# A change to a kernel

A Trainium2 kernel in Tile for eight cores. Each change is traced through the code before it is run; then its result is given, and at the end why.

## The inputs

From the reference program:

~~~python
D_MODEL = 1024
BATCH = 1
SEQ = 128
DEPTH = 1
DEC_BATCH = 1
DEC_SEQ = 256
PAST_LEN = 128
GRID_W = 64
FOURIER_WIDTH = D_MODEL
N_FOURIER_GROUPS = 8
FOURIER_GROUP_DIM = FOURIER_WIDTH // N_FOURIER_GROUPS
N_RET_HEADS = D_MODEL // 256
RET_HEAD_DIM = 128
RET_WIDTH = N_RET_HEADS * RET_HEAD_DIM
CHUNK = 128
IN_WIDTH = FOURIER_WIDTH + 4 * RET_WIDTH + 2 * D_MODEL
N_EXPERTS = 64
N_EXPERT_GROUPS = 8
TOPK_GROUPS = 4
TOP_K = 8
EXPERT_DIM = 256
SHARED_DIM = 256
ROUTED_SCALE = 2.5
ROPE_BASE = 10000.0
EPS = 1e-6
kernel_name = 'hybrid_fnet_retention_moe_diffusion_step'
_drawn_inputs = setup_float32
def setup_float32(seed: int = 0) -> dict:
    key = jax.random.key(0)
    ks = jax.random.split(key, 32)
    f32 = jnp.float32
    n = lambda i, shape, s: jax.random.normal(ks[i], shape, f32) * s
    gam = 1.0 - 2.0 ** (-5.0 - jnp.arange(N_RET_HEADS, dtype=f32))
    decay0 = jnp.log(gam) - jnp.log1p(-gam)
    st_shape = (DEC_BATCH, DEPTH, N_RET_HEADS, RET_HEAD_DIM, RET_HEAD_DIM)
    return {
        'x_prompt': n(0, (BATCH, SEQ, D_MODEL), 1.0),
        'x_sample': n(1, (DEC_BATCH, DEC_SEQ, D_MODEL), 1.0),
        'state_ret_fwd': n(2, st_shape, 0.5),
        'state_ret_bwd': n(3, st_shape, 0.5),
        'c': n(4, (DEC_BATCH, D_MODEL), 1.0),
        'c_ctx': n(5, (D_MODEL,), 1.0),
        'w_ada': n(6, (DEPTH, D_MODEL, 6 * D_MODEL), 0.5 * D_MODEL ** -0.5),
        'b_ada': n(7, (DEPTH, 6 * D_MODEL), 0.02),
        'norm1_g': 1.0 + n(8, (DEPTH, D_MODEL), 0.01),
        'norm2_g': 1.0 + n(9, (DEPTH, D_MODEL), 0.01),
        'w_in': n(10, (DEPTH, D_MODEL, IN_WIDTH), D_MODEL ** -0.5),
        'ret_decay_fwd': decay0[None] + n(11, (DEPTH, N_RET_HEADS), 0.01),
        'ret_decay_bwd': decay0[None] + n(12, (DEPTH, N_RET_HEADS), 0.01),
        'ret_gn_g': 1.0 + n(13, (DEPTH, RET_WIDTH), 0.01),
        'w_four_out': n(14, (DEPTH, FOURIER_WIDTH, D_MODEL), FOURIER_WIDTH ** -0.5),
        'w_ret_out': n(15, (DEPTH, RET_WIDTH, D_MODEL), RET_WIDTH ** -0.5),
        'w_out': n(16, (DEPTH, D_MODEL, D_MODEL), D_MODEL ** -0.5),
        'w_router': n(17, (DEPTH, D_MODEL, N_EXPERTS), D_MODEL ** -0.5),
        'router_bias': n(18, (DEPTH, N_EXPERTS), 0.01),
        'w_exp_gate': n(19, (DEPTH, N_EXPERTS, D_MODEL, EXPERT_DIM), D_MODEL ** -0.5),
        'w_exp_up': n(20, (DEPTH, N_EXPERTS, D_MODEL, EXPERT_DIM), D_MODEL ** -0.5),
        'w_exp_down': n(21, (DEPTH, N_EXPERTS, EXPERT_DIM, D_MODEL), EXPERT_DIM ** -0.5),
        'w_shared_gate': n(22, (DEPTH, D_MODEL, SHARED_DIM), D_MODEL ** -0.5),
        'w_shared_up': n(23, (DEPTH, D_MODEL, SHARED_DIM), D_MODEL ** -0.5),
        'w_shared_down': n(24, (DEPTH, SHARED_DIM, D_MODEL), SHARED_DIM ** -0.5),
        'final_norm_g': 1.0 + n(25, (D_MODEL,), 0.01),
    }
def setup_float32(seed=0):
    import zlib
    import numpy as np
    out = dict(_drawn_inputs(seed))
    spreads = {}
    factors = {'state_ret_fwd': 5.785,
     'state_ret_bwd': 4.86,
     'norm1_g': 5.297,
     'norm2_g': 3.075,
     'ret_gn_g': 6.639,
     'final_norm_g': 5.604}
    for name, (base, spread) in spreads.items():
        noise = np.random.default_rng([zlib.crc32(name.encode()), seed]).standard_normal(out[name].shape)
        drawn = base * np.exp(spread * noise) if base else spread * noise
        out[name] = __import__('jax').numpy.asarray(drawn.astype(out[name].dtype))
    for name, factor in factors.items():
        out[name] = (out[name] * factor).astype(out[name].dtype)
    return out
def setup_inputs():
    return {k: jnp.asarray(v).astype(jnp.bfloat16) for k, v in setup_float32(0).items()}
~~~

## The kernel

This version passes the check below. Parts that the changes do not touch are left out, as marked.

~~~python
import numpy as np
import ml_dtypes
from concourse import mybir, bass
BF = mybir.dt.bfloat16
F32 = mybir.dt.float32
F32R = mybir.dt.float32r
AF = mybir.ActivationFunctionType
ALU = mybir.AluOpType
AX = mybir.AxisListType
PE8 = ("core_a", "core_b", "hbm")
PE4 = ("core_a", "core_b")
EPS = 1e-6
# ... lines 13 to 25 left out
def _tables():
    nf = 32
    inv = 10000.0 ** (-np.arange(nf, dtype=np.float64) / nf)
    r = np.repeat(np.arange(4), 64).astype(np.float64)
# ... lines 30 to 43 left out
    ident = np.eye(128)
# ... lines 45 to 48 left out
    bf = np.ascontiguousarray(np.concatenate([_bf(ident), _bf(rot.T), _bf(center), hi, lo, _bf(np.triu(np.ones((128, 128))))], 1))
    f32 = np.ascontiguousarray(np.concatenate([cosT, sinT], 1).astype(np.float32))
    return bf, f32
def kernel(tc, ins, outs):
    nc = tc.nc
    G8 = [list(range(8))]
    V, S, T, P = nc.vector, nc.scalar, nc.tensor, nc.gpsimd
    pid = nc.partition_id()
    hid_ = pid // 2
    bft, f32t = _tables()
    bft_d = nc.inline_tensor(bft, name="bf_consts")
    f32_d = nc.inline_tensor(f32t, name="f32_consts")
# ... lines 61 to 70 stand in the diff
    vec2 = tile([16, 128], BF, "vec2")
    nc.scalar.dma_start(out=vec2[0:8, :], in_=ins["c"][0].rearrange("(a b) -> a b", b=128))
    nc.scalar.dma_start(out=vec2[8:16, :], in_=ins["c_ctx"].rearrange("(a b) -> a b", b=128))
    x_sb = p1.tile([128, 3, 1024], BF, name="x_sb", tag="x_sb")
    nc.scalar.dma_start(out=x_sb[:, 0:2, :], in_=ins["x_sample"][0].rearrange("(t p) d -> p t d", p=128))
    nc.scalar.dma_start(out=x_sb[:, 2, :], in_=ins["x_prompt"][0])
    wada = ins["w_ada"][0].rearrange("(k p) n -> p k n", p=128)
    wa1 = sb.tile([128, 8, 256], BF, name="wa1", tag="wsd")
    nc.sync.dma_start(out=wa1[:], in_=wada[:, :, bass.ds(pid * 256, 256)])
    cb = tile([128, bft.shape[1]], BF, "cb")
    idi = tile([128, 128], F32, "idi")
    P.iota(idi[:], [[1, 128]], base=0, channel_multiplier=-1, allow_small_or_imprecise_dtypes=True)
    ident_t = tile([128, 128], BF, "ident")
    V.tensor_scalar(ident_t[:], idi[:], 0.0, None, ALU.is_equal)
# ... lines 85 to 101 stand in the diff
    s0 = tile([128, 2, 128], BF, "s0")
    xo = tile([48, 1024], BF, "xo")
    wa2 = sb.tile([128, 8, 512], BF, name="wa2", tag="wsg")
    wfo = tile([128, 8, 1024], BF, "wfo")
    wro = tile([128, 4, 1024], BF, "wro")
    wout = tile([128, 8, 1024], BF, "wout")
# ... lines 108 to 113 stand in the diff
        load_qkvg(2)
        nc.sync.dma_start(out=cf[:], in_=f32_d[:, :])
        nc.sync.dma_start(out=s0[:, 0, :], in_=ins["state_ret_fwd"][0, 0, 0])
        nc.sync.dma_start(out=s0[:, 1, :], in_=ins["state_ret_bwd"][0, 0, 0])
        load_qkvg(3)
        nc.sync.dma_start(out=win[:, :, 640:896], in_=wi[:, :, bass.ds(3072 + pid * 256, 256)])
        nc.sync.dma_start(out=wa2[:], in_=wada[:, :, bass.ds(2048 + pid * 512, 512)])
        nc.sync.dma_start(out=xo[0:32, :], in_=ins["x_sample"][0][bass.ds(pid * 32, 32), :])
        nc.sync.dma_start(out=xo[32:48, :], in_=ins["x_prompt"][0][bass.ds(pid * 16, 16), :])
        nc.sync.dma_start(out=wfo[:], in_=ins["w_four_out"][0].rearrange("(k p) n -> p k n", p=128))
        nc.sync.dma_start(out=wro[:], in_=ins["w_ret_out"][0].rearrange("(k p) n -> p k n", p=128))
        nc.sync.dma_start(out=wout[:], in_=ins["w_out"][0].rearrange("(k p) n -> p k n", p=128))
        nc.sync.dma_start(out=wrt[:], in_=ins["w_router"][0].rearrange("(k p) n -> p k n", p=128))
        nc.sync.dma_start(out=rbias[:], in_=ins["router_bias"][:, :].broadcast_to([48, 64]))
# ... lines 128 to 132 left out
    def load_expert(e):
        g, d = weg[e], wed[e]
        nc.sync.dma_start(out=g[:, :, 0:256], in_=ins["w_exp_gate"][0, e].rearrange("(k p) n -> p k n", p=128))
        nc.sync.dma_start(out=g[:, :, 256:512], in_=ins["w_exp_up"][0, e].rearrange("(k p) n -> p k n", p=128))
        nc.sync.dma_start(out=d[:], in_=ins["w_exp_down"][0, e].rearrange("(k p) n -> p k n", p=128))
    def hold(e):
        for t_ in (weg[e][0:1, 0, 0:1], weg[e][0:1, 0, 256:257], wed[e][0:1, 0, 0:1]):
            P.memset(t_, 0.0)
    NPRE = 2
    alloc_experts(sb, range(NPRE))
    o = 0
    def nxt(n):
        nonlocal o
        r = cb[:, o:o + n]
# ... lines 147 to 150 left out
    for _ in range(2):
        cdsd, msd, c2a, ms2a = nxt(256), nxt(128), nxt(256), nxt(256)
        TB.append(dict(cdsd=cdsd, cd=cdsd[:, 0:128], msd=msd, ce=c2a[:, 0:256:2], co=c2a[:, 1:256:2], se=ms2a[:, 0:256:2], so=ms2a[:, 1:256:2]))
    tri = nxt(128)
    cosT, sinT = cf[:, 0:256], cf[:, 256:512]
    def const(val, dt, name):
        t = tile([128, 128], dt, name)
        V.memset(t[:].bitcast(F32) if dt == F32R else t[:], val)
        return t
    onesf = const(1.0, F32, "onesf")
    ones128 = const(1.0 / 128, F32R, "ones128")
    onesd = const(1.0 / 1024, F32R, "onesd")
    def split(hi, lo, src):
        S.copy(hi, src)
# ... lines 165 to 197 stand in the diff
                    T.matmul(mp[:, j], wt[:, k, j * 128:(j + 1) * 128], scTk[:, k], start=(k == 0), stop=(k == 7))
            mlo = tile([128, nt, 2], F32, name + "lo")
# ... lines 200 to 251 stand in the diff
        P.iota(ei[:], [[-128, 2], [1, 256]], base=0, channel_multiplier=-1, allow_small_or_imprecise_dtypes=True)
        darg = tile([128, 512], F32, "darg")
        emx = tile([128, 512], F32, "emx")
        V.tensor_scalar(darg[:], ei[:], 0.0, lg[:, 0:1], ALU.max, ALU.mult)
        V.tensor_scalar(emx[:], ei[:], 0.0, lg[:, 1:2], ALU.min, ALU.mult)
        V.tensor_sub(darg[:], darg[:], emx[:])
        DT = tile([128, 512], F32, "DT")
        S.activation(DT[:], darg[:], AF.Exp, bias=lnq[:, 0:1])
        iq = tile([128, 512], F32, "iq")
        P.iota(iq[:, 0:256], [[1, 256]], base=1, channel_multiplier=0, allow_small_or_imprecise_dtypes=True)
        P.iota(iq[:, 256:512], [[-1, 256]], base=256, channel_multiplier=0, allow_small_or_imprecise_dtypes=True)
        ik = tile([128, 2], F32, "ik")
        P.iota(ik[:, 0:1], [[0, 1]], base=127, channel_multiplier=-1, allow_small_or_imprecise_dtypes=True)
        P.iota(ik[:, 1:2], [[0, 1]], base=0, channel_multiplier=1, allow_small_or_imprecise_dtypes=True)
        qw = tile([128, 2, 256], F32, "qw")
        kw = tile([128, 2], F32, "kw")
        for j in range(2):
            S.activation(qw[:, j, :], iq[:, j * 256:(j + 1) * 256], AF.Exp, bias=lnq[:, 0:1], scale=lg[:, j:j + 1])
            S.activation(kw[:, j:j + 1], ik[:, j:j + 1], AF.Exp, scale=lg[:, j:j + 1])
        modT = tile([128, 48, 2], F32, "modT")
        V.tensor_tensor(modT[:, 0:16, :], m1a, vT[:, 0:16].unsqueeze(2).broadcast_to([128, 16, 2]), ALU.add)
        A1 = tile([128, 8, 2], F32, "A1")
        V.scalar_tensor_tensor(A1[:], modT[:, 8:16, :], 1.0, vT[:, 48:56].unsqueeze(2).broadcast_to([128, 8, 2]), ALU.add, ALU.mult)
        hTh = tile([128, 8, 384], BF, "hTh")
        hTl = tile([128, 8, 384], BF, "hTl")
        hT = (hTh, hTl)
# ... lines 278 to 294 stand in the diff
            pps = [new() for _ in cols]
            if cols == [None]:
                for t in range(3):
                    for d in range(8):
                        for h in range(2):
                            T.matmul(pps[0][:, t * 128:(t + 1) * 128], hT[h][:, d, t * 128:(t + 1) * 128], win[:, d, 256:384], start=(d == 0 and h == 0), stop=(d == 7 and h == 1))
                return pps
            for d in range(8):
                for pp, col in zip(pps, cols):
                    for h in range(2):
                        T.matmul(pp[:], win[:, d, col:col + 128], hT[h][:, d, :], start=(d == 0 and h == 0), stop=(d == 7 and h == 1))
            return pps
# ... lines 307 to 311 left out
        uh = tile([128, 384], BF, "uh")
        ul = tile([128, 384], BF, "ul")
        split(uh[:], ul[:], pu[:])
        def tb(n):
            return (TB[0][n], TB[1][n])
        fh = lateb[:].rearrange("p a b -> p (a b)")[:, 3072:3840].rearrange("p (t c) -> p t c", t=3)
        fl = lateb[:].rearrange("p a b -> p (a b)")[:, 3840:4608].rearrange("p (t c) -> p t c", t=3)
        fps = []
        for t in range(3):
            fvp = new(256)
            mm3(fvp[:], (uh[:, t * 128:(t + 1) * 128], ul[:, t * 128:(t + 1) * 128]), tb("cdsd"))
            fps.append(fvp)
        fsb = late(0, 3, F32)
        S.copy(fsb[:, 0, :], fps[0][:])
        V.tensor_tensor(fsb[:, 1, :], fsb[:, 0, :], fps[1][:], ALU.subtract)
        V.tensor_tensor(fsb[:, 0, :], fsb[:, 0, :], fps[1][:], ALU.add)
        S.copy(fsb[:, 2, :], fps[2][:])
        split(fh[:], fl[:], fsb[:])
        fop = new()
        for o_, t, c_, s_ in ((fop[:, 0:128], 0, "ce", "se"), (fop[:, 128:256], 1, "co", "so"), (fop[:, 256:384], 2, "cd", "msd")):
# ... lines 332 to 339 stand in the diff
            l_ = tile([128, 384], BF, nm + "l")
            split(h_[:], l_[:], pq_[:])
            pr = new(256)
            T.matmul(pr[:], rotT, h_[:, 0:256], start=True, stop=False)
            T.matmul(pr[:], rotT, l_[:, 0:256], start=False, stop=True)
            t1 = tile([128, 256], F32, f"rope_a{j}")
            V.tensor_tensor(t1[:], pq_[:, 0:256], cosT, ALU.mult)
            t2 = tile([128, 256], F32, f"rope_b{j}")
            V.tensor_tensor(t2[:], pr[:], sinT, ALU.mult)
            V.tensor_tensor(t1[:], t1[:], t2[:], ALU.add)
            split(h_[:, 0:256], l_[:, 0:256], t1[:])
            qk.append((h_, l_))
        (qh, ql), (kh, kl) = qk
        (pv,) = projs([None])
        vh = tile([128, 3, 128], BF, "vh")
        vl = tile([128, 3, 128], BF, "vl")
        split(vh[:], vl[:], pv[:].rearrange("p (a b) -> p a b", a=3))
        pTf = late(3, 3, F32)
        for j in range(2):
            sp = new(256)
            mm3(sp[:], (kh[:, j * 128:(j + 1) * 128], kl[:, j * 128:(j + 1) * 128]), (qh[:, 0:256], ql[:, 0:256]))
            V.tensor_tensor(pTf[:, j, :], sp[:], DT[:, j * 256:(j + 1) * 256], ALU.mult)
        sp = new(128)
        mm3(sp[:], (kh[:, 256:384], kl[:, 256:384]), (qh[:, 256:384], ql[:, 256:384]))
        V.tensor_tensor(pTf[:, 2, 0:128], sp[:], DT[:, 0:128], ALU.mult)
        pTh = lateb[:].rearrange("p a b -> p (a b)")[:, 4608:5376].rearrange("p (t c) -> p t c", t=3)
        pTl = lateb[:].rearrange("p a b -> p (a b)")[:, 5376:6144].rearrange("p (t c) -> p t c", t=3)
        split(pTh[:, 0:2], pTl[:, 0:2], pTf[:, 0:2])
        split(pTh[:, 2, 0:128], pTl[:, 2, 0:128], pTf[:, 2, 0:128])
        crs = tile([128, 2, 256], F32, "crs")
        for j in range(2):
            cr = new(256)
            T.matmul(cr[:], s0[:, j, :], qh[:, 0:256], start=True, stop=False)
            T.matmul(cr[:], s0[:, j, :], ql[:, 0:256], start=False, stop=True)
            V.tensor_tensor(crs[:, j, :], cr[:], qw[:, j, :], ALU.mult)
        V.tensor_tensor(crs[:, 0, :], crs[:, 0, :], crs[:, 1, :], ALU.add)
        op = new()
        for j in range(2):
            mm3(op[:, 0:256], (vh[:, j, :], vl[:, j, :]), (pTh[:, j, :], pTl[:, j, :]), j == 0, j == 1)
        mm3(op[:, 256:384], (vh[:, 2, :], vl[:, 2, :]), (pTh[:, 2, 0:128], pTl[:, 2, 0:128]))
        of = tile([128, 384], F32, "of")
        V.tensor_tensor(of[:, 0:256], op[:, 0:256], crs[:, 0, :], ALU.add)
        S.copy(of[:, 256:384], op[:, 256:384])
        oh = tile([128, 384], BF, "oh")
        ol = tile([128, 384], BF, "ol")
        split(oh[:], ol[:], of[:])
        ocp = new()
        T.matmul(ocp[:], center, oh[:], start=True, stop=False)
# ... lines 388 to 407 stand in the diff
        ktw = tile([128, 2, 128], BF, "ktw")
        ktf = tile([128, 128], F32, "ktwl")
        V.tensor_copy(ktf[:], ktp[:, 0])
        V.tensor_tensor(ktf[:], ktf[:], ktp[:, 1], ALU.add)
        for j in range(2):
            V.tensor_scalar(ktw[:, j, :], ktf[:], kw[:, j:j + 1], None, ALU.mult)
        stp = new(256)
        for j in range(2):
# ... lines 416 to 424 stand in the diff
                P.memset(t_, 0.0)
            for e in range(NPRE):
                hold(e)
            cc.wait_inc(cc.sems[0], inc, acquire=[rx[:]])
        nc.sync.dma_start(out=wsg[:, :, 0:256], in_=ins["w_shared_gate"][0].rearrange("(k p) n -> p k n", p=128))
        nc.sync.dma_start(out=wsg[:, :, 256:512], in_=ins["w_shared_up"][0].rearrange("(k p) n -> p k n", p=128))
# ... lines 431 to 448 stand in the diff
                return pool.tile(shape, dt, name=name, tag=SHARE[name])
            return p3.tile(shape, dt, name=name)
        xop = pt([128, 8, 48], BF, "tr", 2)
        for d in range(8):
# ... lines 453 to 459 stand in the diff
                s_ = src[:, :, c:c + 1].broadcast_to([128, 8, b - a])
                if g is None:
                    P.tensor_copy(t[:, :, a:b], s_)
# ... lines 463 to 468 stand in the diff
        g2e = expand("g2e", modT[:, 40:48, :])
        fo = pt([128, 8, 48], F32, "mm", 6)
        ro = pt([128, 8, 48], F32, "mm", 6)
        fx = tile([128, 2, 8, 48], BF, "fx")
        split(fx[:, 0], fx[:, 1], rx[:, :, 0:48])
        rr = tile([128, 2, 4, 48], BF, "rr")
        split(rr[:, 0], rr[:, 1], rx[:, 0:8:2, 48:96])
        for d in range(8):
            for k in range(8):
                for h in range(2):
                    T.matmul(fo[:, d, :], wfo[:, k, d * 128:(d + 1) * 128], fx[:, h, k, :], start=(k == 0 and h == 0), stop=(k == 7 and h == 1))
        for d in range(8):
            for k in range(4):
                for h in range(2):
                    T.matmul(ro[:, d, :], wro[:, k, d * 128:(d + 1) * 128], rr[:, h, k, :], start=(k == 0 and h == 0), stop=(k == 3 and h == 1))
# ... lines 484 to 491 stand in the diff
        mx = pt([128, 8, 48], F32, "mm", 6)
        for d in range(8):
            for k in range(8):
                for h in range(2):
                    T.matmul(mx[:, d, :], wout[:, k, d * 128:(d + 1) * 128], mgb[:, h, k, :], start=(k == 0 and h == 0), stop=(k == 7 and h == 1))
        x1 = tile([128, 8, 48], F32, "x1")
        V.tensor_tensor(x1[:], mx[:], g1e[:], ALU.mult)
# ... lines 499 to 509 stand in the diff
        h2T = tile([128, 8, 48], BF, "h2T")
        V.tensor_tensor(h2f[:], h2f[:], sh2e[:], ALU.add)
        h2l = tile([128, 8, 48], BF, "h2l")
        split(h2T[:], h2l[:], h2f[:])
        lgp = pt([48, 64], F32, "mm", 6)
        for d in range(8):
# ... lines 516 to 524 stand in the diff
        for g in range(8):
            V.max(m8[:, g, :], bi[:, g * 8:(g + 1) * 8])
        gs = tile([48, 8], F32, "gs")
        V.tensor_tensor(gs[:], m8[:, :, 0], m8[:, :, 1], ALU.add)
        gm8 = tile([48, 8], F32, "gm8")
        V.max(gm8[:], gs[:])
        V.tensor_scalar(gs[:], gs[:], gm8[:, 3:4], -1e30, ALU.is_lt, ALU.mult)
        V.tensor_tensor(bi[:].rearrange("p (g e) -> p g e", g=8), bi[:].rearrange("p (g e) -> p g e", g=8), gs[:].unsqueeze(2).broadcast_to([48, 8, 8]), ALU.add)
        t8 = tile([48, 8], F32, "t8")
        V.max(t8[:], bi[:])
        cw = tile([48, 64], F32, "cw")
        cs = tile([48, 1], F32, "cs")
        V.scalar_tensor_tensor(cw[:], bi[:], t8[:, 7:8], sc[:], ALU.is_ge, ALU.mult, accum_out=cs[:])
        V.reciprocal(cs[:], cs[:])
        V.tensor_scalar(cw[:], cw[:], cs[:], 2.5, ALU.mult, ALU.mult)
        hp = tile([48, 1088], BF, "hp")
        htp = pt([48, 1024], BF, "tr", 2)
        for d in range(8):
            T.transpose(htp[:, d * 128:(d + 1) * 128], h2T[:, d, :], ident)
        S.copy(hp[:, 0:1024], htp[:])
        P.tensor_copy(hp[:, 1024:1088], cw[:])
        hg = tile([128, 3, 1088], BF, "hg")
        with tc.collective(replica_groups=G8, shared_outs=[hg[:]], sems=1) as cc:
            inc = cc.remote_dma_broadcast_einops(hg[:], hp[:], remote_sem=cc.sems[0], repeat="R (b j) f -> S (R j) b f", sizes=dict(b=3, j=16))
            for e in range(4, 8):
                hold(e)
# ... lines 551 to 563 stand in the diff
        for d in range(8):
# ... lines 565 to 571 stand in the diff
    ownb = tile([128, 3, 8], BF, "ownb")
    V.tensor_copy(ownb[:], own[:])
    msk = tile([128, 3, 8], BF, "msk")
    V.tensor_scalar(msk[:], own[:], 0.0, None, ALU.is_gt)
    onesb = tile([128, 128], BF, "onesb")
    P.memset(onesb[:], 1.0)
    iotaC = tile([128, C], F32, "iotaC")
    P.iota(iotaC[:], [[1, C]], base=1, channel_multiplier=0, allow_small_or_imprecise_dtypes=True)
    mo = tile([128, 8, 8, 48], BF, "mo")
    accA = tile([128, 8, 384], BF, "accA")
    hgat = tile([128, 8, 8, C], BF, "hgat")
    ysb = tile([C, 8, 1024], BF, "ysb")
    ST = tile([C, 8, 384], BF, "ST")
# ... lines 585 to 587 left out
    with tc.psum_pool(name="ps3", bufs=1) as ps:
        def pt(shape, dt, tag, bufs):
            return ps.tile(shape, dt, name=tag, tag=tag, bufs=bufs)
        cum = pt([128, 3, 8], F32, "ga", 2)
# ... lines 592 to 595 left out
        V.tensor_tensor(pos[:], cum[:], msk[:], ALU.mult)
# ... lines 597 to 599 left out
        def gather(e0, e1):
            for d in range(8):
                gp = pt([128, 384], F32, "ga", 2)
# ... lines 603 to 605 left out
                (S.copy if d % 2 else V.tensor_copy)(hgat[:, d, e0:e1, :], gp[:, 0:n].rearrange("p (e c) -> p e c", c=C))
# ... lines 607 to 631 left out
        def scatter(es_, d, first, last):
            sp = pt([128, 384], F32, "sc", 2)
            for e in es_:
                T.matmul(sp[:], ysb[:, e, d * 128:(d + 1) * 128], ST[:, e, :], start=(e == es_[0]), stop=(e == es_[-1]))
            if first:
                S.copy(accA[:, d, :], sp[:])
            elif not last:
                V.tensor_tensor(accA[:, d, :], sp[:], accA[:, d, :], ALU.add)
            else:
                V.tensor_tensor(mo[:, :, d, :].rearrange("p s (b j) -> p b s j", b=3), sp[:].rearrange("p (b s j) -> p b s j", b=3, s=8),
                                accA[:, d, :].rearrange("p (b s j) -> p b s j", b=3, s=8), ALU.add)
# ... lines 643 to 654 left out
        for d in range(8):
            scatter([7], d, False, True)
    mr = tile([128, 384], BF, "mr")
    mov = mo[:].rearrange("p s d j -> p s (d j)")
    with tc.collective(replica_groups=G8, shared_outs=[mr[:]], shared_ins=[mov], sems=1) as cc:
        inc = cc.remote_dma_broadcast_einops(mr[:], mov, remote_sem=cc.sems[0], reduce="R p S f -> S p f", op=ALU.add)
        cc.wait_inc(cc.sems[0], inc, acquire=[mr[:]], acquire_for_writing=[mov])
    with tc.psum_pool(name="ps4", bufs=1) as ps:
        x2 = tile([128, 8, 48], F32, "x2")
        V.tensor_tensor(x2[:].rearrange("p d j -> p (d j)"), sh_o[:].rearrange("p d j -> p (d j)"), mr[:], ALU.add)
        V.tensor_tensor(x2[:], x2[:], g2e[:], ALU.mult)
# ... lines 666 to 676 stand in the diff
        yp = ps.tile([48, 1024], BF, name="yp")
        for d in range(8):
            T.transpose(yp[:, d * 128:(d + 1) * 128], yT[:, d, :], ident)
        y = tile([48, 1024], BF, "y")
        V.tensor_copy(y[:], yp[:])
    ya = tile([48, 8, 1024], BF, "ya")
    with tc.collective(replica_groups=G8, shared_outs=[ya[:]], sems=1) as cc:
        inc = cc.remote_dma_broadcast_einops(ya[:], y[:], remote_sem=cc.sems[0], repeat="R p f -> S p R f")
        cc.wait_inc(cc.sems[0], inc, acquire=[ya[:]])
    nc.sync.dma_start(out=outs[1][0].rearrange("(s p) d -> p s d", s=8), in_=ya[0:32])
    nc.scalar.dma_start(out=outs[0][0].rearrange("(s p) d -> p s d", s=8), in_=ya[32:48])
    es.close()
~~~

## The check

Each version is built for the chip and then run in the instruction-level simulator with its race detector on. The run must end, and the outputs must be finite and agree with the reference within bounds. A version can fail by a data race, a semaphore race, a deadlock, NaN or inf, wrong values, a read of memory that it has not written, or a refusal by the build. The simulator fills memory that was never written with NaN and refuses most reads of bytes that still belong to an earlier tile. Tile gives a tile its slot at its first write; tiles of one tag take their slots in the order in which the code first writes them, while other ready work may be reordered; a deadlock over slots is found when the kernel is built. The race detector takes semaphore waits and drains, with what follows from them, as order. Queue order serves between TensorE's matmuls and transposes, except in the row-tile case below; on another engine it does not order a compute instruction's write after an earlier compute instruction's read, whatever the distance. It also counts as data races, when nothing orders them, two engines on one PSUM bank and 32-partition quadrant, reads included; two matmuls from different row tiles of one tiling mode into one bank and quadrant; and two Pool instructions in which different Q7 cores both read or both write the same 16 partitions, the cores being counted from each operand's start partition. A wait on an engine's compute instruction covers its earlier compute instructions. Most reads of SBUF or PSUM bytes last written under another tensor's name are refused, padding included.

## Change 1, to the kernel above

~~~diff
--- before.py
+++ after.py
@@ -61,10 +61,11 @@
     from contextlib import ExitStack
     es = ExitStack()
     sb = es.enter_context(tc.sbuf_pool(name="sb", bufs=1))
+    es.enter_context(tc.manual_schedule(engines={mybir.EngineType.SP, mybir.EngineType.Pool}))
     es1 = ExitStack()
     p1 = es1.enter_context(tc.sbuf_pool(name="p1", bufs=1))
-    EARLY = set("""idi zz cf win xnT hTh hTl hfull0 hfull1 junk junk2 ei emx emn darg DT uh ul vec vec2 fh fl fsb st s0 sgc
-        qh kh ql kl rope_a0 rope_a1 rope_b0 rope_b1 qf kf vh vl sg pTf pTh pTl crs of oh ol osq orr qw ktw ktwl iq diag rsB onesf""".split())
+    EARLY = set("""idi zz cf win hTh hTl hfull0 hfull1 junk2 ei emx emn darg DT uh ul vec vec2 fh fl fsb s0 sgc
+        qh kh ql kl rope_a0 rope_a1 rope_b0 rope_b1 qf kf vh vl sg pTf pTh pTl crs of oh ol osq orr qw ktw ktwl iq rsB""".split())
     def tile(shape, dt, name):
         return (p1 if name in EARLY else sb).tile(shape, dt, name=name)
     vec = tile([73, 128], BF, "vec")
@@ -85,17 +86,16 @@
     ident = ident_t[:]
     zz = tile([128, 512], BF, "zz")
     V.memset(zz[:], 0.0)
+    dec = tile([128, 2], BF, "dec")
+    nc.sync.dma_start(out=dec[:, 0:1], in_=ins["ret_decay_fwd"][:, :].broadcast_to([128, 1]))
+    nc.sync.dma_start(out=dec[:, 1:2], in_=ins["ret_decay_bwd"][:, :].broadcast_to([128, 1]))
     P.dma_start(out=vec[0:48, :], in_=ins["b_ada"][0].rearrange("(a b) -> a b", b=128))
     P.dma_start(out=vec[48:56, :], in_=ins["norm1_g"][0].rearrange("(a b) -> a b", b=128))
+    P.dma_start(out=vec[72:73, :], in_=ins["ret_gn_g"][:, :])
     P.dma_start(out=vec[56:64, :], in_=ins["norm2_g"][0].rearrange("(a b) -> a b", b=128))
     P.dma_start(out=vec[64:72, :], in_=ins["final_norm_g"].rearrange("(a b) -> a b", b=128))
-    P.dma_start(out=vec[72:73, :], in_=ins["ret_gn_g"][:, :])
-    dec = tile([128, 2], BF, "dec")
-    P.dma_start(out=dec[:, 0:1], in_=ins["ret_decay_fwd"][:, :].broadcast_to([128, 1]))
-    P.dma_start(out=dec[:, 1:2], in_=ins["ret_decay_bwd"][:, :].broadcast_to([128, 1]))
     win = tile([128, 8, 896], BF, "win")
     wi = ins["w_in"][0].rearrange("(k p) n -> p k n", p=128)
-    nc.sync.dma_start(out=win[:, :, 512:640], in_=wi[:, :, bass.ds(pid * 128, 128)])
     def load_qkvg(j):
         nc.sync.dma_start(out=win[:, :, j * 128:(j + 1) * 128], in_=wi[:, :, bass.ds(1024 + 512 * j + hid_ * 128, 128)])
     cf = tile([128, f32t.shape[1]], F32, "cf")
@@ -108,6 +108,7 @@
     wrt = tile([128, 8, 64], BF, "wrt")
     rbias = tile([48, 64], BF, "rbias")
     def load_mid():
+        nc.sync.dma_start(out=win[:, :, 512:640], in_=wi[:, :, bass.ds(pid * 128, 128)])
         load_qkvg(1)
         load_qkvg(0)
         nc.sync.dma_start(out=cb[:, 128:], in_=bft_d[:, 128:])
@@ -165,33 +166,47 @@
         V.tensor_tensor(lo, src, hi, ALU.subtract)
     epst = tile([128, 1], F32, "epst")
     V.memset(epst[:], EPS)
-    def rsqrt(out, in_, scale=1.0):
-        S.activation(out, in_, AF.Ln, bias=epst[0:out.shape[0], 0:1], scale=scale)
-        S.activation(out, out, AF.Exp, scale=-0.5)
-    def div1p(out, e, num):
-        V.tensor_scalar(e, e, 1.0, None, ALU.add)
-        V.reciprocal(e, e)
-        V.tensor_tensor(out, num, e, ALU.mult)
+    mhalf = sb.tile([128, 3], F32, name="mhalf")
+    P.memset(mhalf[:], -0.5)
+    def diag_bcast(out, rs, n, w):
+        for t in range(n):
+            dg = diagt[0:w, t, 0:w]
+            V.tensor_scalar(dg, ident[0:w, 0:w], rs[:, t:t + 1], None, ALU.mult)
+            T.matmul(out[:, t * w:(t + 1) * w], onesf[0:w, :], dg, start=True, stop=True)
+    diagt = sb.tile([128, 3, 128], F32, name="diagt")
+    onec = sb.tile([128, 2], F32R, name="onec")
+    V.memset(onec[:].bitcast(F32), 1.0)
+    dx = sb.tile([128, 2], F32, name="dx")
+    V.tensor_copy(dx[:], dec[:])
+    dab = sb.tile([128, 2], F32, name="dab")
+    V.tensor_scalar(dab[:], dx[:], -1.0, None, ALU.mult)
+    V.tensor_tensor(dab[:], dab[:], dx[:], ALU.min)
+    S.activation(dab[:], dab[:], AF.Exp)
+    S.activation(dab[:], dab[:], AF.Ln, bias=1.0)
+    lg = sb.tile([128, 2], F32, name="lg")
+    V.tensor_scalar(lg[:], dx[:], 0.0, None, ALU.min)
+    V.tensor_sub(lg[:], lg[:], dab[:])
     with tc.psum_pool(name="ps1", bufs=1) as ps:
         def pt(shape, dt, tag, bufs):
             return ps.tile(shape, dt, name=tag, tag=tag, bufs=bufs)
         warm = pt([128, 512], F32, "mm", 6)
         def heat(n, rhs):
             for i in range(n):
-                T.matmul(warm[:], zz[:, 0:128], rhs, start=True, stop=True)
+                T.matmul(warm[:, 0:rhs.shape[-1]], zz[:, 0:128], rhs, start=True, stop=True)
         heat(9, zz[:])
         vps = pt([128, 96], BF, "tr", 2)
         T.transpose(vps[:, 0:16], vec2[:, :], ident[0:16, 0:16])
         vT = tile([128, 96], F32, "vT")
         V.tensor_copy(vT[:, 72:88], vps[:, 0:16])
         sgc = tile([128, 16], F32, "sgc")
-        S.activation(sgc[:], vT[:, 72:88], AF.Exp, scale=-1.0)
+        S.activation(sgc[:], vT[:, 72:88], AF.Tanh, scale=0.5)
+        V.tensor_scalar(sgc[:], sgc[:], 1.0, 0.5, ALU.add, ALU.mult)
         scf = tile([128, 16], F32, "scf")
-        div1p(scf[:], sgc[:], vT[:, 72:88])
+        V.tensor_tensor(scf[:], sgc[:], vT[:, 72:88], ALU.mult)
         scT = tile([128, 2, 16], BF, "scT")
         split(scT[:, 0], scT[:, 1], scf[:])
         scTk = scT[:].rearrange("p h (c k) -> p k h c", c=2)
-        def mod_part(wt, nt, name):
+        def mod_mm(wt, nt, name):
             mp = pt([128, nt, 2, 2], F32, "mm", 6)
             for j in range(nt):
                 for k in range(8):
@@ -200,52 +215,37 @@
             V.tensor_copy(mlo[:], mp[:, :, 1])
             m = tile([128, nt * 2], F32, name)
             V.tensor_tensor(m[:].rearrange("p (t c) -> p t c", c=2), mp[:, :, 0], mlo[:], ALU.add)
-            ma = tile([128, 8, nt * 2], F32, name + "a")
-            with tc.collective(replica_groups=G8, shared_outs=[ma[:]], sems=1) as cc:
-                inc = cc.remote_dma_broadcast_einops(ma[:], m[:], remote_sem=cc.sems[0], repeat="R p f -> S p R f")
-                if nt == 2:
-                    P.memset(win[0:1, 0, 128:129], 0.0)
-                    P.memset(win[0:1, 0, 0:1], 0.0)
-                    P.memset(cb[0:1, 128:129], 0.0)
-                cc.wait_inc(cc.sems[0], inc, acquire=[ma[:]])
-            return ma[:].rearrange("p r (t c) -> p (r t) c", c=2)
-        m1a = mod_part(wa1, 2, "m1")
+            return m
+        m1 = mod_mm(wa1, 2, "m1")
+        m1a = tile([128, 8, 4], F32, "m1a")
+        with tc.collective(replica_groups=G8, shared_outs=[m1a[:]], sems=1) as cc:
+            inc = cc.remote_dma_broadcast_einops(m1a[:], m1[:], remote_sem=cc.sems[0], repeat="R p f -> S p R f")
+            P.memset(win[0:1, 0, 512:513], 0.0)
+            cc.wait_inc(cc.sems[0], inc, acquire=[m1a[:]])
+        m1a = m1a[:].rearrange("p r (t c) -> p (r t) c", c=2)
+        load_mid()
         vps = pt([128, 96], BF, "tr", 2)
         T.transpose(vps[:, 0:73], vec[:, :], ident[0:73, 0:73])
         V.tensor_copy(vT[:, 0:72], vps[:, 0:72])
-        V.tensor_copy(vT[:, 88:89], vps[:, 72:73])
+        V.tensor_scalar(vT[:, 88:89], vps[:, 72:73], 0.5, None, ALU.mult)
         load_mid()
         ss = tile([128, 3], F32, "ss")
-        junk = tile([128, 1024], BF, "junk")
+        rs = tile([128, 3], F32, "rs")
         junk2 = tile([128, 1024], BF, "junk2")
-        S.activation(junk[:], x_sb[:, 0, :], AF.Square, accum_out=ss[:, 0:1])
-        V.scalar_tensor_tensor(junk2[:], x_sb[:, 1, :], 1.0, x_sb[:, 1, :], ALU.mult, ALU.mult, accum_out=ss[:, 1:2])
-        S.activation(junk[:], x_sb[:, 2, :], AF.Square, accum_out=ss[:, 2:3])
-        rs = tile([128, 3], F32, "rs")
-        rsqrt(rs[:], ss[:], 1.0 / 1024)
-        rsp = pt([128, 384], F32, "mm", 6)
-        diag = tile([128, 3, 128], F32, "diag")
+        xT = p1.tile([128, 8, 384], BF, name="xT")
         for t in range(3):
-            V.tensor_scalar(diag[:, t, :], ident, rs[:, t:t + 1], None, ALU.mult)
-            T.matmul(rsp[:, t * 128:(t + 1) * 128], onesf[:], diag[:, t, :], start=True, stop=True)
-        rsB = tile([128, 384], F32, "rsB")
-        S.copy(rsB[:], rsp[:])
-        xnT = p1.tile([128, 8, 384], F32, name="xnT", tag="xnT")
-        for t in range(3):
+            V.scalar_tensor_tensor(junk2[:], x_sb[:, t, :], 1.0, x_sb[:, t, :], ALU.mult, ALU.mult, accum_out=ss[:, t:t + 1])
             xp = pt([128, 8, 128], BF, "tr", 2)
             for d in range(8):
                 T.transpose(xp[:, d, :], x_sb[:, t, d * 128:(d + 1) * 128], ident)
-            V.tensor_tensor(xnT[:, :, t * 128:(t + 1) * 128], xp[:], rsB[:, t * 128:(t + 1) * 128].unsqueeze(1).broadcast_to([128, 8, 128]), ALU.mult)
-        dx = tile([128, 2], F32, "dx")
-        V.tensor_copy(dx[:], dec[:])
-        dab = tile([128, 2], F32, "dab")
-        V.tensor_scalar(dab[:], dx[:], -1.0, None, ALU.mult)
-        V.tensor_tensor(dab[:], dab[:], dx[:], ALU.min)
-        S.activation(dab[:], dab[:], AF.Exp)
-        S.activation(dab[:], dab[:], AF.Ln, bias=1.0)
-        lg = tile([128, 2], F32, "lg")
-        V.tensor_scalar(lg[:], dx[:], 0.0, None, ALU.min)
-        V.tensor_sub(lg[:], lg[:], dab[:])
+            S.copy(xT[:, :, t * 128:(t + 1) * 128], xp[:])
+        P.tensor_scalar(rs[:], ss[:], 1.0 / 1024, EPS, ALU.mult, ALU.add)
+        P.tensor_tensor(rs[:], rs[:], mhalf[:], ALU.pow)
+        rsp = pt([128, 384], F32, "mm", 6)
+        diag_bcast(rsp, rs, 3, 128)
+        rsB = tile([128, 384], F32, "rsB")
+        S.copy(rsB[:], rsp[:])
+        heat(8, xT[:, 0:4, 0:128].rearrange("p a b -> p (a b)") if False else xT[:, 0, 0:384])
         lnq = tile([128, 1], F32, "lnq")
         V.memset(lnq[:], float(np.log(128.0 ** -0.5)))
         ei = tile([128, 512], F32, "ei")
@@ -278,17 +278,17 @@
         for d in range(8):
             hf = tile([128, 384], F32, f"hfull{d % 2}")
             for c, (a, b) in enumerate(((0, 256), (256, 384))):
-                S.activation(hTh[:, d, a:b], xnT[:, d, a:b], AF.Identity, bias=modT[:, d, c:c + 1], scale=A1[:, d, c:c + 1])
-                V.tensor_scalar(hf[:, a:b], xnT[:, d, a:b], A1[:, d, c:c + 1], modT[:, d, c:c + 1], ALU.mult, ALU.add)
-            P.tensor_tensor(hTl[:, d, :], hf[:], hTh[:, d, :], ALU.subtract)
-        pay = p1.tile([128, 8, 4, 48], F32, name="pay", tag="x_sb")
-        lateb = p1.tile([128, 12, 512], BF, name="lateb", tag="xnT")
+                V.scalar_tensor_tensor(hf[:, a:b], xT[:, d, a:b], A1[:, d, c:c + 1], rsB[:, a:b], ALU.mult, ALU.mult)
+                S.activation(hTh[:, d, a:b], hf[:, a:b], AF.Identity, bias=modT[:, d, c:c + 1])
+                V.scalar_tensor_tensor(hTl[:, d, a:b], hf[:, a:b], modT[:, d, c:c + 1], hTh[:, d, a:b], ALU.add, ALU.subtract)
+        pay = p1.tile([128, 8, 200], F32, name="pay", tag="x_sb")
+        lateb = p1.tile([128, 12, 512], BF, name="lateb")
         def late(a, n, dt):
             v = lateb[:, a:a + n, :].rearrange("p a b -> p (a b)")
             return (v.bitcast(F32) if dt == F32 else v).rearrange("p (t c) -> p t c", t=3)
         def shard(ap384, item, fn):
-            fn(pay[:, :, item, 0:32], ap384[:, 0:256].rearrange("p (s j) -> p s j", s=8))
-            fn(pay[:, :, item, 32:48], ap384[:, 256:384].rearrange("p (s j) -> p s j", s=8))
+            fn(pay[:, :, item * 48:item * 48 + 32], ap384[:, 0:256].rearrange("p (s j) -> p s j", s=8))
+            fn(pay[:, :, item * 48 + 32:item * 48 + 48], ap384[:, 256:384].rearrange("p (s j) -> p s j", s=8))
         def new(n=384):
             return pt([128, n], F32, "mm", 6)
         def projs(cols):
@@ -332,8 +332,8 @@
             mm3(o_, (fh[:, t, 0:128], fl[:, t, 0:128]), tb(c_), True, False)
             mm3(o_, (fh[:, t, 128:256], fl[:, t, 128:256]), tb(s_), False, True)
         for par in range(2):
-            V.tensor_copy(pay[:, :, 0, par:32:2], fop[:, par * 128:(par + 1) * 128].rearrange("p (s j) -> p s j", s=8))
-        V.tensor_copy(pay[:, :, 0, 32:48], fop[:, 256:384].rearrange("p (s j) -> p s j", s=8))
+            V.tensor_copy(pay[:, :, par:32:2], fop[:, par * 128:(par + 1) * 128].rearrange("p (s j) -> p s j", s=8))
+        V.tensor_copy(pay[:, :, 32:48], fop[:, 256:384].rearrange("p (s j) -> p s j", s=8))
         qk = []
         for j, (pq_, nm) in enumerate(((pq, "q"), (pk, "k"))):
             h_ = tile([128, 384], BF, nm + "h")
@@ -388,20 +388,28 @@
         T.matmul(ocp[:], center, ol[:], start=False, stop=True)
         osq = tile([128, 384], F32R, "osq")
         S.activation(osq[:], ocp[:], AF.Square)
-        vrp = new()
-        T.matmul(vrp[:], ones128[:], osq[:], start=True, stop=True)
+        vrp = new(6)
+        for t in range(3):
+            T.matmul(vrp[:, 2 * t:2 * t + 2], osq[:, t * 128:(t + 1) * 128], onec[:], start=True, stop=True)
+        rso = tile([128, 3], F32, "rso")
+        V.tensor_copy(rso[:], vrp[:, 0:6:2])
+        P.tensor_scalar(rso[:], rso[:], 1.0 / 128, EPS, ALU.mult, ALU.add)
+        P.tensor_tensor(rso[:], rso[:], mhalf[:], ALU.pow)
+        rop = new()
+        diag_bcast(rop, rso, 3, 128)
         orr = tile([128, 384], F32, "orr")
-        rsqrt(orr[:], vrp[:])
+        S.copy(orr[:], rop[:])
         V.tensor_tensor(orr[:], orr[:], ocp[:], ALU.mult)
         (pg,) = projs([384])
         sg = tile([128, 384], F32, "sg")
-        S.activation(sg[:], pg[:], AF.Sigmoid)
-        V.tensor_tensor(sg[:], sg[:], pg[:], ALU.mult)
+        S.activation(sg[:], pg[:], AF.Tanh, scale=0.5)
+        V.scalar_tensor_tensor(sg[:], sg[:], 1.0, pg[:], ALU.add, ALU.mult)
         V.scalar_tensor_tensor(orr[:], orr[:], vT[:, 88:89], sg[:], ALU.mult, ALU.mult)
         shard(orr, 1, V.tensor_copy)
-        m2a = mod_part(wa2, 4, "m2")
+        m2 = mod_mm(wa2, 4, "m2")
+        P.tensor_copy(pay[:, :, 192:200], m2[:].unsqueeze(1).broadcast_to([128, 8, 8]))
         for j, pgt in enumerate(projs([640, 768])):
-            shard(pgt, 2 + j, lambda o_, i_: S.activation(o_, i_, AF.Sigmoid))
+            shard(pgt, 2 + j, lambda o_, i_: S.activation(o_, i_, AF.Tanh, scale=0.5))
         ktp = pt([128, 2, 128], BF, "tr", 2)
         T.transpose(ktp[:, 0], kh[:, 256:384], ident)
         T.transpose(ktp[:, 1], kl[:, 256:384], ident)
@@ -416,9 +424,9 @@
             T.matmul(stp[:, j * 128:(j + 1) * 128], ktw[:, j, :], vh[:, 2, :], start=True, stop=True)
         st = tile([128, 256], BF, "st")
         V.tensor_copy(st[:], stp[:])
-        rx = tile([128, 8, 192], F32, "rx")
+        rx = tile([128, 8, 200], F32, "rx")
         with tc.collective(replica_groups=G8, shared_outs=[rx[:]], sems=1) as cc:
-            inc = cc.remote_dma_broadcast_einops(rx[:], pay[:].rearrange("p s i j -> p s (i j)"), remote_sem=cc.sems[0], rearrange="R p S f -> S p R f")
+            inc = cc.remote_dma_broadcast_einops(rx[:], pay[:], remote_sem=cc.sems[0], rearrange="R p S f -> S p R f")
             wsg = tile([128, 8, 512], BF, "wsg")
             wsd = tile([128, 2, 1024], BF, "wsd")
             for t_ in (wsg[0:1, 0, 0:1], wsg[0:1, 0, 256:257], wsd[0:1, 0, 0:1]):
@@ -431,18 +439,12 @@
         nc.sync.dma_start(out=wsd[:], in_=ins["w_shared_down"][0].rearrange("(k p) n -> p k n", p=128))
         for e in range(NPRE):
             load_expert(e)
-        sta = tile([128, 8, 256], BF, "sta")
-        with tc.collective(replica_groups=G8, shared_outs=[sta[:]], sems=1) as cc:
-            inc = cc.remote_dma_broadcast_einops(sta[:], st[:], remote_sem=cc.sems[0], repeat="R p f -> S p R f")
-            cc.wait_inc(cc.sems[0], inc, acquire=[sta[:]])
-        for j in range(2):
-            nc.scalar.dma_start(out=outs[2 + j][0, 0].rearrange("h p e -> p h e"), in_=sta[:, 0:8:2, j * 128:(j + 1) * 128])
         es1.close()
         p3 = es.enter_context(tc.sbuf_pool(name="p3", bufs=1, reuse_waits="tile"))
         alloc_experts(p3, range(NPRE, 8))
         for e in range(NPRE, 4):
             load_expert(e)
-        SHARE = dict(ya="wfo", hgat="wfo", ysb="wout", mo="wsg", accA="wro", ST="rx", x2="mg", x2q="mg2", y="hp", h2f="g1e", mgb="fx", yT="h2T")
+        SHARE = dict(ya="wfo", hgat="wfo", ysb="wout", mo="wsg", accA="wro", ST="rx", x2="mg", x2q="mg2", y="hp", h2f="g1e", mgb="fx", yT="h2T", sh_o="sh2e")
         def tile(shape, dt, name):
             if name in SHARE:
                 pool = sb if SHARE[name] in ("wfo", "wout", "wsg", "wro", "rx") else p3
@@ -453,7 +455,7 @@
             T.transpose(xop[:, d, :], xo[:, d * 128:(d + 1) * 128], ident[0:48, 0:48])
         xoT = tile([128, 8, 48], F32, "xoT")
         V.tensor_copy(xoT[:], xop[:])
-        V.tensor_tensor(modT[:, 16:48, :], m2a, vT[:, 16:48].unsqueeze(2).broadcast_to([128, 32, 2]), ALU.add)
+        V.tensor_tensor(modT[:, 16:48, :].rearrange("p (r t) c -> p r t c", t=4), rx[:, :, 192:200].rearrange("p r (t c) -> p r t c", c=2), vT[:, 16:48].rearrange("p (r t) -> p r t", t=4).unsqueeze(3).broadcast_to([128, 8, 4, 2]), ALU.add)
         def expand(name, src, plus1=False, g=None):
             t = tile([128, 8, 48], F32, name)
             for c, (a, b) in enumerate(((0, 32), (32, 48))):
@@ -463,6 +465,7 @@
                 else:
                     V.scalar_tensor_tensor(t[:, :, a:b], s_, 1.0, g.unsqueeze(2).broadcast_to([128, 8, b - a]), ALU.add, ALU.mult)
             return t
+        V.tensor_scalar(modT[:, 16:24, :], modT[:, 16:24, :], 0.5, None, ALU.mult)
         g1e = expand("g1e", modT[:, 16:24, :])
         sh2e = expand("sh2e", modT[:, 24:32, :])
         A2e = expand("A2e", modT[:, 32:40, :], g=vT[:, 56:64])
@@ -484,8 +487,8 @@
         gv = rx[:, :, 96:192].rearrange("p r (i j) -> p r i j", i=2)
         mg = tile([128, 8, 48], F32, "mg")
         mg2 = tile([128, 8, 48], F32, "mg2")
-        V.tensor_tensor(mg[:].rearrange("p (r i) j -> p r i j", i=2), gv[:, 0:4], fo[:].rearrange("p (r i) j -> p r i j", i=2), ALU.mult)
-        V.tensor_tensor(mg2[:].rearrange("p (r i) j -> p r i j", i=2), gv[:, 4:8], ro[:].rearrange("p (r i) j -> p r i j", i=2), ALU.mult)
+        V.scalar_tensor_tensor(mg[:].rearrange("p (r i) j -> p r i j", i=2), gv[:, 0:4], 1.0, fo[:].rearrange("p (r i) j -> p r i j", i=2), ALU.add, ALU.mult)
+        V.scalar_tensor_tensor(mg2[:].rearrange("p (r i) j -> p r i j", i=2), gv[:, 4:8], 1.0, ro[:].rearrange("p (r i) j -> p r i j", i=2), ALU.add, ALU.mult)
         V.tensor_tensor(mg[:], mg[:], mg2[:], ALU.add)
         mgb = tile([128, 2, 8, 48], BF, "mgb")
         split(mgb[:, 0], mgb[:, 1], mg[:])
@@ -499,11 +502,18 @@
         V.tensor_tensor(x1[:], x1[:], xoT[:], ALU.add)
         x1q = tile([128, 8, 48], F32R, "x1q")
         S.activation(x1q[:], x1[:], AF.Square)
-        msp = pt([128, 48], F32, "mm", 6)
-        for d in range(8):
-            T.matmul(msp[:], onesd[:], x1q[:, d, :], start=(d == 0), stop=(d == 7))
-        r2 = tile([128, 48], F32, "r2")
-        rsqrt(r2[:], msp[:])
+        def tok_rstd(x_, ptf, name):
+            vp = ptf([48, 2])
+            for d in range(8):
+                T.matmul(vp[:], x_[:, d, :], onec[:], start=(d == 0), stop=(d == 7))
+            r_ = sb.tile([48, 1], F32, name=name)
+            V.tensor_copy(r_[:], vp[:, 0:1])
+            P.tensor_scalar(r_[:], r_[:], 1.0 / 1024, EPS, ALU.mult, ALU.add)
+            P.tensor_tensor(r_[:], r_[:], mhalf[0:48, 0:1], ALU.pow)
+            rp = ptf([128, 48])
+            diag_bcast(rp, r_, 1, 48)
+            return rp
+        r2 = tok_rstd(x1q, lambda sh: pt(sh, F32, "mm", 6), "r2")
         h2f = tile([128, 8, 48], F32, "h2f")
         V.tensor_tensor(h2f[:], x1[:], r2[:].unsqueeze(1).broadcast_to([128, 8, 48]), ALU.mult)
         V.tensor_tensor(h2f[:], h2f[:], A2e[:], ALU.mult)
@@ -516,9 +526,8 @@
             T.matmul(lgp[:], h2T[:, d, :], wrt[:, d, :], start=(d == 0), stop=False)
             T.matmul(lgp[:], h2l[:, d, :], wrt[:, d, :], start=False, stop=(d == 7))
         sc = tile([48, 64], F32, "sc")
-        S.activation(sc[:], lgp[:], AF.Exp, scale=-1.0)
-        V.tensor_scalar(sc[:], sc[:], 1.0, None, ALU.add)
-        V.reciprocal(sc[:], sc[:])
+        S.activation(sc[:], lgp[:], AF.Tanh, scale=0.5)
+        V.tensor_scalar(sc[:], sc[:], 0.5, 0.5, ALU.mult, ALU.add)
         bi = tile([48, 64], F32, "bi")
         V.tensor_tensor(bi[:], sc[:], rbias[:], ALU.add)
         m8 = tile([48, 8, 8], F32, "m8")
@@ -551,13 +560,19 @@
             cc.wait_inc(cc.sems[0], inc, acquire=[hg[:]])
         for e in range(4, 8):
             load_expert(e)
+        sta = tile([128, 8, 256], BF, "sta")
+        with tc.collective(replica_groups=G8, shared_outs=[sta[:]], sems=1) as cc:
+            inc = cc.remote_dma_broadcast_einops(sta[:], st[:], remote_sem=cc.sems[0], repeat="R p f -> S p R f")
+            cc.wait_inc(cc.sems[0], inc, acquire=[sta[:]])
+        for j in range(2):
+            nc.scalar.dma_start(out=outs[2 + j][0, 0].rearrange("h p e -> p h e"), in_=sta[:, 0:8:2, j * 128:(j + 1) * 128])
         shp = pt([128, 4, 48], F32, "mm", 6)
         for f in range(4):
             for d in range(8):
                 T.matmul(shp[:, f, :], wsg[:, d, f * 128:(f + 1) * 128], h2T[:, d, :], start=(d == 0), stop=(d == 7))
         shs = tile([128, 2, 48], F32, "shs")
-        S.activation(shs[:], shp[:, 0:2, :], AF.Exp, scale=-1.0)
-        div1p(shs[:], shs[:], shp[:, 0:2, :])
+        S.activation(shs[:], shp[:, 0:2, :], AF.Tanh, scale=0.5)
+        V.scalar_tensor_tensor(shs[:], shs[:], 1.0, shp[:, 0:2, :], ALU.add, ALU.mult)
         shh = tile([128, 2, 48], BF, "shh")
         V.tensor_tensor(shh[:], shs[:], shp[:, 2:4, :], ALU.mult)
         sho = pt([128, 8, 48], F32, "mm", 6)
@@ -565,7 +580,7 @@
             for f in range(2):
                 T.matmul(sho[:, d, :], wsd[:, f, d * 128:(d + 1) * 128], shh[:, f, :], start=(f == 0), stop=(f == 1))
         sh_o = tile([128, 8, 48], F32, "sh_o")
-        V.tensor_copy(sh_o[:], sho[:])
+        V.tensor_scalar(sh_o[:], sho[:], 0.5, None, ALU.mult)
     C = 96
     own = tile([128, 3, 8], F32, "own")
     V.tensor_copy(own[:], hg[:, :, 1024:1088][:, :, bass.ds(V.partition_id() * 8, 8)])
@@ -666,11 +681,7 @@
         V.tensor_tensor(x2[:], x2[:], x1[:], ALU.add)
         x2q = tile([128, 8, 48], F32R, "x2q")
         S.activation(x2q[:], x2[:], AF.Square)
-        msp = ps.tile([128, 48], F32, name="msp")
-        for d in range(8):
-            T.matmul(msp[:], onesd[:], x2q[:, d, :], start=(d == 0), stop=(d == 7))
-        r3 = tile([128, 48], F32, "r3")
-        rsqrt(r3[:], msp[:])
+        r3 = tok_rstd(x2q, lambda sh: ps.tile(sh, F32, name="msp", bufs=2), "r3")
         V.tensor_tensor(x2[:], x2[:], r3[:].unsqueeze(1).broadcast_to([128, 8, 48]), ALU.mult)
         yT = tile([128, 8, 48], BF, "yT")
         V.tensor_tensor(yT[:], x2[:], vT[:, 64:72].unsqueeze(2).broadcast_to([128, 8, 48]), ALU.mult)
~~~

### Trace

**Step 1. Hunks in order.**
- SP and Pool go under `manual_schedule`. EARLY loses xnT, junk, diag, onesf and st.
- The `dec` loads move to SP, and the `win` 512:640 load moves into `load_mid`.
- `rsqrt` and `div1p` give way to `mhalf`, `diag_bcast`, `diagt` and `onec`. The decay arithmetic moves up.
- Sigmoids become Tanh forms. `mod_part` becomes `mod_mm`, and m1 keeps its collective.
- `load_mid()` gains a second call. `xT` (BF16) replaces `xnT`, and hTh/hTl use new formulas.
- `pay` and `rx` grow to 200 columns, with m2 in 192:200. `lateb` gets its own slot.
- The group norm uses `vrp` [128,6] and `rop`.
- The `sta` collective moves after the hg collective, and sh_o shares tag sh2e.
- The factors 0.5 are folded in, and `tok_rstd` serves r2 and r3.

**Step 2. Two calls of `load_mid`.** The added call follows the m1a collective, and the old one remains as a context line after vT. Does a rewrite hurt? Both calls write the same bytes from the same DRAM into the same tile objects (win, cb, cf, s0, wa2, xo, wfo and so on). Between them stand only the transpose of `vec` and two copies into vT, with `ident` taken from `ident_t`, not cb. No consumer lies between, and Tile derives the write-after-write waits on these tracked tiles. The cost is time only. The memset of `win[0:1, 0, 512:513]` is followed by the load of 512:640, which overwrites it.

**Step 3. Order on Pool and SP.** Could fixed order close a cycle? Code order is itself a valid serial order. SP loads need only the preceding Pool memset; Pool's `P.tensor_tensor(rs[:], rs[:], mhalf[:], ALU.pow)` needs V's ss from x_sb, loaded on the ACT queue. `P.tensor_copy(pay[:, :, 192:200], ...)` needs m2, from wa2, loaded earlier on SP. The wsg memset needs wa2 released, and its last reader is the m2 matmul, earlier in code. No edge points backward.

**Step 4. PSUM slots.** Tag mm has 6 slots and tr has 2, which is 8 banks. `warm` now lives until `heat(8, ... xT[:, 0, 0:384])`: shape[-1] is 384, within 512, and xT is fully written for t = 0, 1, 2. That precedes every projection. Later come ocp, vrp and rop, of which at most two are live together. In the Fourier part pq, pk, three fps and then fop make six, with warm already released. In ps4, `msp` has bufs=2 plus yp: three banks.

**Step 5. The row statistics.** For t=0, ss[:,0] is accumulated in F32 and junk2 is overwritten; t=2 fills ss[:,2]. Pool forms ss/1024+EPS, then the power −0.5 against mhalf [128,3]. `diag_bcast` builds diag(rs) and multiplies by onesf: out[m,n] = rs[n]. Columns are 0:128, 128:256 and 256:384. Each start clears bits, not data, and the column ranges are disjoint. Between trips V writes different diagt slices, and reuse in later calls is a tracked WAR. Both Pool operations start at partition 0, so each Q7 core keeps its own partitions. Whether Pool accepts ALU.pow, the Trainium skill does not say; that stays a small build risk.

**Step 6. Group norm and tok_rstd.** `T.matmul(vrp[:, 2t:2t+2], osq[:, t*128:...], onec[:])` gives 128 tokens by 2 equal sums, and `vrp[:, 0:6:2]` takes three columns. Every source column was written. Scaling by 1/128 replaces ones128. In tok_rstd, vp is [48,2] and accumulates over d=0 (start) to d=7 (stop), r_ is [48,1], and diag uses ident[0:48,0:48] with onesf[0:48]: K=48, M=128, N=48 into rp [128,48]. The consumer takes one PSUM input, as VectorE allows. onesf is now in sb, so it survives es1.close; ident_t and diagt are in sb as well.

**Step 7. h.** hf = xT·A1·rsB, hTh = bf16(hf+shift), hTl = (hf+shift)−hTh. This is the earlier value without rounding xT, which is a transpose of BF16 data. The columns are 0:256 and 256:384, written before each read.

**Step 8. Payload.** Item 0 fills 0:32 by parity and 32:48; item 1 fills 48:96; items 2 and 3 fill 96:192; m2 fills 192:200. All 200 columns are written, so nothing of x_sb shows through its shared slot. Slot size is max(6144, 6400) = 6400 bytes. Rank r computed tiles 16+4r..16+4r+3, and `modT[:, 16:48]` with t=4 reads rx[r, 192:200] as (t c): indices agree. ST needs 6144 bytes of the 6400-byte rx slot, after rx's last reads at mg2.

**Step 9. Halves.** Sigmoid = 0.5(1+tanh(x/2)). The merge gates use (gv+1), and 0.5 enters `modT[:, 16:24, :]`, read only by g1e. The retention gate takes it from vT[:,88], which is set by tensor_scalar 0.5. The shared expert takes it in sh_o. The router `sc` has 0.5·t+0.5, and sgc has (t+1)·0.5. No factor is missing or doubled.

**Step 10. The moved `sta`.** Its sender st has left EARLY, so es1.close no longer frees it before the send. sta is now made after the second `def tile`, so it lies in p3. Did the old block's waits protect p1's reuse? The rx block still waits with `acquire=[rx[:]]`, and pay is a tracked operand of the remote send, so p3 tiles over it carry the release dependency. `shared_outs=[sta[:]]` brings peers' readiness into the collective, as for hg just above. The stores read sta after `acquire=[sta[:]]`.

**Step 11. sh_o on tag sh2e.** Both are [128,8,48] F32 in p3. The only reader of sh2e, `V.tensor_tensor(h2f[:], h2f[:], sh2e[:], ALU.add)`, precedes sho. sh_o is read in ps4, and no later tile takes that tag.

**Step 12. Space.** p1 gains 6144+256 and loses 2048+1536+512+512: about +1.8 KiB. sb gains diagt, onesf, st and 256 for rx (about 2.8 KiB) and loses sta (4096) and m2a (256). p3 gains 4096 and loses sh_o and the r2/r3 tiles. The net is under about 1 KiB in either phase. The total cannot be formed from the printed lines.

**Step 13. Operand forms.** The new scalar_tensor_tensor on mg has three free dimensions per operand, two of which merge (i and j are contiguous). Pool's compute instructions touch SBUF only, among others mhalf, ss, rs, rso, r_, m2 and pay.

**Step 14. Weighing.** No certain fault was found. The riskiest new accesses are the m2 columns of pay, closed by `P.tensor_copy(pay[:, :, 192:200], ...)` ahead of the send, and the late send of st, closed by its removal from EARLY. Residual risk is a build refusal over Pool's pow or space. The forecast is a pass.

Verdict before the run: it passes the check (chance of passing: 75 in 100).

### Result

The version passed the check.

## Why change 1 passed

A near version deadlocked:

~~~text
concourse.bass_interp.DeadlockException: Deadlock detected!
Core 0, ins I-789, BassTilePoolBoundary (release boundary of pool p1) from kernel.py::442 deadlocked waiting for instruction I-1193, InstMatmult from kernel.py::175 to complete in instruction I-789
Core 0, ins I-789, BassTilePoolBoundary (release boundary of pool p1) from kernel.py::442 deadlocked waiting for instruction I-2049, InstMatmult from kernel.py::175 to complete in instruction I-789
Core 0, ins I-789, BassTilePoolBoundary (release boundary of pool p1) from kernel.py::442 deadlocked waiting for instruction I-2098, BassTileRelease from test.py::544 to start in instruction I-789
[cut]
~~~

From that version to this one:

~~~diff
--- before.py
+++ after.py
@@ -66,5 +66,5 @@
     p1 = es1.enter_context(tc.sbuf_pool(name="p1", bufs=1))
     EARLY = set("""idi zz cf win hTh hTl hfull0 hfull1 junk2 ei emx emn darg DT uh ul vec vec2 fh fl fsb s0 sgc
-        qh kh ql kl rope_a0 rope_a1 rope_b0 rope_b1 qf kf vh vl sg pTf pTh pTl crs of oh ol osq orr qw ktw ktwl iq rsB onesf""".split())
+        qh kh ql kl rope_a0 rope_a1 rope_b0 rope_b1 qf kf vh vl sg pTf pTh pTl crs of oh ol osq orr qw ktw ktwl iq rsB""".split())
     def tile(shape, dt, name):
         return (p1 if name in EARLY else sb).tile(shape, dt, name=name)
@@ -445,5 +445,5 @@
         for e in range(NPRE, 4):
             load_expert(e)
-        SHARE = dict(ya="wfo", hgat="wfo", ysb="wout", mo="wsg", accA="wro", ST="rx", x2="mg", x2q="mg2", y="hp", h2f="g1e", mgb="fx", yT="h2T")
+        SHARE = dict(ya="wfo", hgat="wfo", ysb="wout", mo="wsg", accA="wro", ST="rx", x2="mg", x2q="mg2", y="hp", h2f="g1e", mgb="fx", yT="h2T", sh_o="sh2e")
         def tile(shape, dt, name):
             if name in SHARE:
~~~

The version passes, and the place where it could most easily have broken is `onesf`. The change makes `diag_bcast` read it in `T.matmul(..., onesf[0:w, :], dg, ...)`, and `tok_rstd` calls that helper for `r2` and `r3`, after `es1.close()`. A pool can be released only once every accessor of its tiles has finished.

With `onesf` in `EARLY` the tile lies in p1. The p1 boundary then needs the `r2` and `r3` matmuls. Those need `x1q` or `x2q`, p3 tiles, and p3 is opened after the close, on space that p1 gives back: a cycle, of which the printed part of the message shows the boundary's half.

The near version's message shows this: I-789, "release boundary of pool p1", waits for I-1193 and I-2049, both "InstMatmult from kernel.py::175". By the hunk headers line 442 is `es1.close()` and line 175 the matmul of `diag_bcast`, whose only calls after the close are those for `r2` and `r3`. I-2098 is likely the release of `onesf`; the message names no tile. Of the two differing lines, only the `EARLY` line alters p1's accessors. Without `onesf` there, `tile` puts it in `sb`, so late matmuls no longer hold the boundary. The rule comes from the message and the code.

The kernel before the change also kept `onesf` in p1, but its one printed matmul, for `rsp`, ran before the close.

The trace in hindsight. Step 6 decided it: "onesf is now in sb, so it survives es1.close". It left out the cycle that a p1 tile would cause.

Step 3, "SP loads need only the preceding Pool memset": false. `load_expert` for experts 2 and 3 writes p3 tiles, which take space that p1 must first release, and the second `load_mid` follows the first one's writes.

Step 10, "The rx block still waits": false. `wait_inc` holds no engine there; later accesses of `rx` wait. The same step misread `st`: in p1 it would have held the boundary until its send, not been freed before it.

Step 4's count of six rested on left-out lines around `pq` and `pk`; step 10's release of `pay` was a guess. The pass settles Pool's `ALU.pow` and space for the build and simulator; on a chip, not run.

To carry over. When a change makes a constant tile be read by a helper that is also called after its pool closes, list every call of the helper and check that the tile's pool outlives the last one; otherwise the pool boundary waits for that call, and where the call needs tiles of a pool opened on the space given back, that is a cycle.
